# A change to a kernel

A Trainium2 kernel in raw Bass. Each change is traced through the code before it is run; then its result is given, and at the end why.

## The inputs

From the reference program:

~~~python
D_MODEL = 1024
BATCH = 1
SEQ = 256
DEPTH = 2
HEAD_DIM = 64
HGRN_WIDTH = D_MODEL // 4
HGRN_HEADS = HGRN_WIDTH // HEAD_DIM
HGRN_KEY_DIM = HEAD_DIM
HGRN_VAL_DIM = HEAD_DIM
HGRN_KEY_WIDTH = HGRN_HEADS * HGRN_KEY_DIM
HGRN_CHUNK = 64
ATTN_WIDTH = 3 * D_MODEL // 8
ATTN_HEADS = ATTN_WIDTH // HEAD_DIM
DILATED_PAIRS = ((128, 1), (512, 4), (2048, 16))
ATTN_BLOCK = 128
NUM_BUCKETS = 32
MAX_DISTANCE = 2048
SSM_WIDTH = D_MODEL - HGRN_WIDTH - ATTN_WIDTH
SSM_HEADS = SSM_WIDTH // HEAD_DIM
SSM_GROUPS = 2
SSM_STATE = 128
SSM_CONV = 4
SSM_CHUNK = 64
SSM_CONV_CH = SSM_WIDTH + 2 * SSM_GROUPS * SSM_STATE
MIX_WIDTH = HGRN_WIDTH + ATTN_WIDTH + SSM_WIDTH
IN_SIZES = (HGRN_KEY_WIDTH, HGRN_KEY_WIDTH, HGRN_WIDTH, HGRN_WIDTH, ATTN_WIDTH, ATTN_WIDTH, ATTN_WIDTH, SSM_WIDTH, SSM_CONV_CH, SSM_HEADS)
IN_COLS = 2 * HGRN_KEY_WIDTH + 2 * HGRN_WIDTH + 3 * ATTN_WIDTH + SSM_WIDTH + SSM_CONV_CH + SSM_HEADS
PEER_HEADS = 8
PEER_NKEYS = 128
PEER_DKEY = 128
def setup_inputs(seed=0):
    out = dict(first_inputs(seed))
    for name, value in second_inputs(seed + 1).items():
        if name != "x":
            out[name + "_2"] = value
    return out
def setup_inputs(seed=0):
    import zlib
    import numpy as np
    out = dict(_drawn_inputs(seed))
    spreads = {}
    factors = {'hgrn_norm_w': 5.056,
     'q_norm_w': 8.0,
     'k_norm_w': 8.0,
     'rel_bias': 2.783,
     'ssm_d': 4.402,
     'ffn_norm_w': 8.0,
     'ret_gn_2': 8.0,
     'sg_ln_2': 8.0,
     'norm_xa_2': 8.0,
     'norm_mem_2': 8.0,
     'norm_ffn_2': 3.745,
     'final_norm_2': 2.852}
    for name, (base, spread) in spreads.items():
        noise = np.random.default_rng([zlib.crc32(name.encode()), seed]).standard_normal(out[name].shape)
        drawn = base * np.exp(spread * noise) if base else spread * noise
        out[name] = jnp.asarray(drawn.astype(out[name].dtype))
    for name, factor in factors.items():
        out[name] = (out[name] * factor).astype(out[name].dtype)
    return out
~~~

## The kernel

This version passes the check below. Parts that the changes do not touch are left out, as marked.

~~~python
from collections import defaultdict
from contextlib import ExitStack, contextmanager
import numpy as np
import concourse.bass as bass
from concourse import mybir
ALU = mybir.AluOpType
ACT = mybir.ActivationFunctionType
AX = mybir.AxisListType
F32 = mybir.dt.float32
F32R = mybir.dt.float32r
U32 = mybir.dt.uint32
P = 128
T = 256
D = 1024
TT = T // P
KD = D // P
# ... lines 17 to 21 left out
HG_HEADS, AT_HEADS, SS_HEADS = 4, 6, 6
# ... lines 23 to 41 left out
STAGES = 4
GATES = T * NKEYS // 2
HELD = BLOCKS // 2
# ... lines 45 to 52 left out
OUT_SLOTS = 3
HELD_SLOTS = 4
BACK = {15 + 2 * k: k for k in range(8)}
IN2 = 3 * 256 + 2 * 256 + 2 * 512 + 512 + 3 * D
RET_HEADS, RET_V = 4, 128
D_FF = 2816
KF = D_FF // P
HYBRID_BLOCKS = [
    ("w_in", 0, KD, 0, 512), ("w_in", 0, KD, 512, 256), ("w_in", 0, KD, 768, 512), ("w_in", 0, KD, 1280, 512),
    ("w_in", 0, KD, 2560, 512), ("w_in", 0, KD, 3072, 390), ("w_in", 0, KD, 1792, 512), ("w_in", 0, KD, 2304, 256),
# ... lines 63 to 68 stand in the diff
        return [((l, "k", pair, n), "xa_k_2", l, 4 * n, 4, 256 * pair, 256) for n in range(2)]
    def values(l, half):
        return [((l, "v", half, n), "xa_v_2", l, 2 * n, 2, 512 * half, 512) for n in range(4)]
    chunks = []
    for l in range(DEPTH):
        def columns4(tag, src, c0):
            chunks.extend(((l, *tag, n), src, l, 4 * n, 4, c0, 256) for n in range(2))
        def rows2(tag, src, n, c0):
            chunks.append(((l, *tag), src, l, 2 * n, 2, c0, 512))
# ... lines 78 to 84 left out
        for half in range(2):
# ... lines 86 to 89 left out
        for half, n in ((0, 0), (0, 1), (1, 0), (1, 1), (0, 2), (0, 3), (1, 2), (1, 3)):
# ... lines 91 to 95 left out
        for half in range(2):
# ... lines 97 to 103 left out
        for half in range(2):
# ... lines 105 to 112 left out
CHUNKS = second_chunks()
AT = {c[0]: g for g, c in enumerate(CHUNKS)}
COLUMNS = {"w_in": IN1, "w_out": D, "peer_w_query": D, "w_in_2": IN2, "w_a_out_2": D, "w_b_out_2": D, "w_c_out_2": D,
# ... lines 116 to 133 left out
class Steps:
    def __init__(self, before=None):
        self.known = before
        self.marks, self.per, self.turns, self.semaphores = {}, {}, {}, {}
class Program:
# ... lines 139 to 141 left out
    def count(self, name=None, stream=None):
        counted = stream or self.own_name
        self.counts[counted] += 1
        if name:
            name = self.named(name)
            assert name not in self.steps.marks, name
            self.steps.marks[name] = (counted, [(loop, base[counted]) for loop, _, base in self.path],
                                      self.counts[counted])
        return self.steps.semaphores[counted], 16 if stream else 1
    def mark(self, name):
        self.steps.marks[self.named(name)] = (self.own_name, [(loop, base[self.own_name]) for loop, _, base in self.path],
                                              self.counts[self.own_name])
# ... lines 154 to 164 left out
        self.steps.turns[name] = turns
# ... lines 166 to 176 left out
        semaphore = self.steps.semaphores[counted]
        if known is None:
            return semaphore, 1
        mine = {name: i for name, i, _ in self.path}
# ... lines 181 to 197 left out
    def at(self, name, back=0):
        if self.steps.known is None:
            return self.steps.semaphores["dma_start"], 1
        marks = self.steps.known.marks
        if self.named(name) in marks:
            return self.value(*marks[self.named(name)], back)
        last = [f"{name}@hybrid{DEPTH - 1}"]
        return self.value(*marks[next(k for k in (name, *last) if k in marks)], back)
    def mine(self, lag=0):
        loops = [(loop, base[self.own_name]) for loop, _, base in self.path]
        return self.value(self.own_name, loops, self.counts[self.own_name] - lag)
# ... lines 209 to 233 left out
        at = 2 * (T + P) + REL + n * P
# ... lines 235 to 238 left out
        at = h * (T + P)
# ... lines 240 to 242 left out
    at = 4 * (T + P)
# ... lines 244 to 248 left out
    return {"common": common, "hybrid_const": hybrid, "second_const": second}
def build(nc, dram, out, steps):
    ctx = ExitStack()
    with ctx:
        def sb(name, shape, dt=F32):
            return ctx.enter_context(nc.sbuf_tensor(name, shape, dt))
        for name in ("vector", "scalar", "tensor", "pool", *(f"dma_w{n}" for n in range(RAW_SLOTS)), "dma_down0", "dma_down1", "dma_up0",
                     "dma_up1", "dma_start", "dma_const", "dma_params", "dma_bias_out", "dma_bias_in", "dma_out", "dma_spill", "dma_back", *(f"dma_late{n}" for n in range(STAGES))):
            steps.semaphores[name] = ctx.enter_context(nc.semaphore(name))
        X = sb("x_res", [P, TT, D])
        with nc.sbuf_tensor("h_t", [P, KD, T], F32) as HT:
            pass
        HT_LO = sb("h_t_lo", [P, KD, T], F32R)
        with nc.sbuf_tensor("ring_lo", [P, RAW_SLOTS, CHUNK_SIZE], F32R) as RAW_LO:
            pass
        RING = sb("ring", [P, 2, 4096])
        RAW = RING[:, :, :].rearrange("p a (b n) -> p (a b) n", n=CHUNK_SIZE)
        COMMON = sb("common_sb", [P, N_COMMON])
        with nc.sbuf_tensor("hot_second0", [P, GROUP, 2, P], F32R) as HOT2_EVEN:
            pass
        with nc.sbuf_tensor("h_t_expert", [P, KD, T], F32R) as HT_EXPERT:
            pass
        PHASE = sb("phase_sb", [P, max(N_PHASE_CONST, KD * T)])
# ... lines 272 to 274 left out
        with nc.sbuf_tensor("one_hot", [P, 3072], F32) as ONE:
            pass
        with nc.sbuf_tensor("hot_first", [P, 2, GROUP, P], F32R) as HOT1, \
                nc.sbuf_tensor("hot_mask", [P, GROUP, P], F32) as MASK:
            pass
        with nc.sbuf_tensor("out_hi", [P, OUT_SLOTS, D], F32R) as OUT_HI:
# ... lines 281 to 287 left out
        with nc.sbuf_tensor("out_lo", [P, OUT_SLOTS, D], F32R) as OUT_LO:
# ... lines 289 to 291 left out
        with nc.sbuf_tensor("arena", [P, 32768], F32) as ARENA:
            pass
        with ExitStack() as second:
# ... lines 295 to 300 left out
            W_HI = over("w_hi", [P, HI_SLOTS, CHUNK_SIZE])
# ... lines 302 to 305 left out
        with nc.sbuf_tensor("held_lo", [P, HELD, 512], F32R) as HELD_LO:
            pass
        DOWN_HI, DOWN_LO = sb("down_hi", [P, 2, 2 * D], F32R), sb("down_lo", [P, 2, 2 * D], F32R)
        UP_HI, UP_LO = sb("up_hi", [P, 2, 2 * D], F32R), sb("up_lo", [P, 2, 2 * D], F32R)
        with nc.sbuf_tensor("hk_t", [P, 2, T], F32) as HK, nc.sbuf_tensor("gate_parts", [P, T, 2], F32R) as PARTS, \
                nc.sbuf_tensor("late_b", [P, 2, GROUP * 64], F32) as LATE_B:
            pass
        with nc.sbuf_tensor("held_hi", [P, HELD_SLOTS, 512], F32R) as HELD_HI:
            pass
        HT_HI = sb("h_t_hi", [P, KD, T], F32R)
        PS = ctx.enter_context(nc.psum_tensor("ps", [P, 8, 512], F32))
# ... lines 317 to 331 left out
        SCR = split(SCR_, "p (t d) -> p t d", t=TT)
# ... lines 333 to 345 left out
        (MIX, BIAS, DT, DC, CD, HANK, QKT, SUM, RISE, GRAM, CROSS, RESET), _ = carve(
            mix_at, TT * D, AT_HEADS * (T + P), 6 * T, T, TT * 64, AT_HEADS * T, 6 * T, 2 * T, 2 * T, 4 * T, 2 * T, 2 * T)
# ... lines 348 to 360 left out
        SC = split(SC, "p (t c n) -> p t c n", t=TT, c=HC)
# ... lines 362 to 371 left out
        (SPAR, _, MT, MK, MV, _, Z3, YA, QKVG, ZG, GT, MER, QKR, QKT2, DM, MEMW), _ = carve(
            after_scr, N_SPAR, KD * T, KD * T, KD * T, TT * D, HI_SLOTS * CHUNK_SIZE, N_Z3, 2 * T, TT * 1536,
            TT * 512, TT * 3 * D, TT * D, TT * 512, 4 * T, 4 * (T + P), DEPTH * KD)
# ... lines 375 to 383 left out
        QKVG, ZG, GT, QKR, R, VN, YC = (split(a, "p (t n) -> p t n", t=TT) for a in (QKVG, ZG, GT, QKR, R, VN, YC))
# ... lines 385 to 392 left out
        def hpar(name, a=0, b=None):
            o, n = HYBRID_PARAMS[name]
            return HPAR[:, o + a:o + (n if b is None else b)]
# ... lines 396 to 398 left out
        def weight_block(sp, blocks, tag, l, j):
            name, k0, k, c0, w = blocks[j]
            if j >= 2:
                sp.e.wait_ge(*sp.at(f"{tag}{j - 2}_mm"))
            for half in range(2):
                kk = k // 2
                first = half * kk
                view = ring(j, k, w)[:, first:first + kk, :]
                cols = COLUMNS[name]
# ... lines 408 to 413 stand in the diff
                ap = bass.AP(tensor=dram["peer_down"].tensor, offset=l * (NKEYS * NKEYS * D) + b * (2 * P * D),
                             ap=[[D, P], [P * D, 2], [1, D]])
                view = RING[:, slot, 0:n].rearrange("p (j n) -> p j n", j=2)
            else:
                ap = bass.AP(tensor=dram["peer_up"].tensor, offset=l * (NKEYS * NKEYS * D) + b * (2 * D),
                             ap=[[NKEYS * D, P], [1, n]])
                view = RING[:, slot, n:2 * n]
            sp.e.dma_start(view, ap).then_inc(*sp.count(name, f"dma_{which}{slot}"))
# ... lines 422 to 446 left out
        def norm_scalar(a, tag, src, ready):
            for name in ready:
                a.e.wait_ge(*a.at(name))
            for t in range(TT):
                a.e.activation(SCR[:, t, :], src[:, t, :], ACT.Square, accum_out=STAT[:, 48 + t:49 + t]) \
                    .then_inc(*a.count(f"{tag}_sq{t}"))
            a.e.wait_ge(*a.at(f"{tag}_ms"))
            a.e.activation(STAT[:, 52:54], STAT[:, 50:52], ACT.Sqrt).then_inc(*a.count(f"{tag}_sd"))
        def norm_vector(v, tag, src):
            v.e.wait_ge(*v.at(f"{tag}_sq1"))
            v.e.tensor_scalar(STAT[:, 50:52], STAT[:, 48:50], 1.0 / D, EPS, ALU.mult, ALU.add) \
                .then_inc(*v.count(f"{tag}_ms"))
            v.e.wait_ge(*v.at(f"{tag}_sd"))
            v.e.reciprocal(STAT[:, 54:56], STAT[:, 52:54]).then_inc(*v.count())
            v.e.wait_ge(*v.mine())
            for t in range(TT):
                v.e.tensor_scalar(SCR[:, t, :], src[:, t, :], STAT[:, 54 + t:55 + t], None, ALU.mult) \
                    .then_inc(*v.count(f"{tag}_xn{t}"))
        def spin(pe, n, bank):
            for _ in range(n):
                pe.e.matmul(PS[:, bank, 0:T], IDENT, COMMON[:, 0:T], start=True, stop=True)
        def turn_tensor(pe, tag, src, nk, ready, free=(), turns=0):
            for name in free:
                pe.e.wait_ge(*pe.at(name))
            spin(pe, turns, 7)
            for t in range(TT):
                pe.e.wait_ge(*pe.at(ready[t]))
                for k0 in range(0, nk, 4):
                    kn = min(4, nk - k0)
                    for k in range(k0, k0 + kn):
                        m = pe.e.transpose(PS[:, 4 + 2 * t + k0 // 4, (k - k0) * P:(k - k0 + 1) * P],
                                           src[:, t, k * P:(k + 1) * P], IDENT)
                    m.then_inc(*pe.count(f"{tag}_t{t}{k0 // 4}"))
        def turn_vector(v, tag, dst, nk, weight):
            for t in range(TT):
                for k0 in range(0, nk, 4):
                    kn = min(4, nk - k0)
                    v.e.wait_ge(*v.at(f"{tag}_t{t}{k0 // 4}"))
                    src = PS[:, 4 + 2 * t + k0 // 4, 0:kn * P].rearrange("p (k n) -> p k n", k=kn)
                    to = dst[:, k0:k0 + kn, t * P:(t + 1) * P]
                    name = f"{tag}_done" if t == TT - 1 and k0 + 4 >= nk else None
                    if weight is None:
                        v.e.tensor_copy(to, src).then_inc(*v.count(name))
                    else:
                        w = weight[:, k0:k0 + kn].unsqueeze(2).broadcast_to([P, kn, P])
                        v.e.tensor_tensor(to, src, w, ALU.mult).then_inc(*v.count(name))
        def product(pe, tag, blocks, j, kind, src, bank, free=(), first=True, last=True):
            _, _, k, _, w = blocks[j]
            pe.e.wait_ge(*pe.at(f"{tag}{j}_in"))
            for name in free:
                pe.e.wait_ge(*pe.at(name))
            W = ring(j, k, w)
            if kind == "tokens":
                for t in range(TT):
                    for c0 in range(0, w, 512):
                        cw = min(512, w - c0)
                        b = bank + (t if w <= 512 else 2 * t + c0 // 512)
                        for kc in range(k):
                            m = pe.e.matmul(PS[:, b, 0:cw], src[:, kc, t * P:(t + 1) * P], W[:, kc, c0:c0 + cw],
                                            start=first and kc == 0, stop=last and kc == k - 1)
            else:
                for c in range(-(-w // P)):
                    cw = min(P, w - c * P)
                    for kc in range(k):
                        m = pe.e.matmul(PS[0:cw, bank + c // 2, (c % 2) * T:(c % 2 + 1) * T],
                                        W[:, kc, c * P:c * P + cw], src[:, kc, :], start=kc == 0, stop=kc == k - 1)
            m.then_inc(*pe.count(f"{tag}{j}_mm"))
        def block_pieces(block):
            _, _, _, c0, w = block
            n = TT * w // 256 if c0 < 2560 else -(-w // P)
            return [(i, i == n - 1) for i in range(n)]
        def product_piece(pe, blocks, j, kind, n):
            _, _, k, _, w = blocks[j]
# ... lines 520 to 549 left out
        def hybrid_scalar(a, l):
# ... lines 551 to 558 left out
            for t in range(TT):
                a.e.activation(HV[:, t, :], PS[:, 2 + t, 0:HG_W], ACT.Copy).then_inc(*a.count("h1_ev" if t else None))
# ... lines 561 to 570 left out
            def tokens_out(j):
                _, _, _, c0, w = HYBRID_BLOCKS[j]
                a.e.wait_ge(*a.at(f"h{j}_mm"))
                for t in range(TT):
                    a.e.activation(U[:, t, c0 - 768:c0 - 768 + w], PS[:, 2 * (j % 2) + t, 0:w], ACT.Copy) \
                        .then_inc(*a.count(f"h{j}_ev" if t else None))
            def channels_out(j):
                a.e.wait_ge(*a.at(f"h{j}_mm"))
# ... lines 579 to 595 left out
            for s in (0, 64):
                a.e.activation(grams[s:s + 32, :, :, s + 32:s + 64],
                               PS[s:s + 32, 6:8, :].rearrange("p i (n t) -> p i n t", t=P)[:, :, :, s + 32:s + 64],
                               ACT.Copy).then_inc(*a.count("merge32" if s else None))
# ... lines 600 to 611 left out
            a.e.activation(DT[0:SS_HEADS, 0, :], PS[0:SS_HEADS, 3, T:2 * T], ACT.Copy).then_inc(*a.count("h5_ev"))
# ... lines 613 to 616 left out
            a.e.activation(STAT[0:SS_HEADS, 56:57], hpar("a_log")[0:SS_HEADS], ACT.Exp).then_inc(*a.count("dt_log"))
# ... lines 618 to 624 left out
            for n in range(5):
                a.e.wait_ge(*a.at(f"pt{n}"))
                w = min(4, 18 - 4 * n) * P
                a.e.activation(PT.rearrange("p h k t -> p (h k t)")[:, n * 512:n * 512 + w], PS[:, 4 + n % 4, 0:w],
                               ACT.Copy).then_inc(*a.count(f"pt{n}_ev"))
            tokens_out(6)
            a.e.wait_ge(*a.at("conv"))
            for c in range(CONV_TILES):
                a.e.activation(XC[:, c, :], XC[:, c, :], ACT.Silu, bias=hpar("conv_b", c, c + 1)) \
                    .then_inc(*a.count(f"xc{c}"))
            tokens_out(7)
            a.e.wait_ge(*a.mine())
# ... lines 637 to 645 stand in the diff
                    h = 4 * (j - 10) + 2 * b
                    a.e.activation(PQ[:, h:h + 2, :].rearrange("p h t -> p (h t)"), PS[:, 2 * (j % 2) + b, :],
                                   ACT.Copy).then_inc(*a.count(f"h{j}_ev" if b else None))
            for t in range(TT):
                a.e.wait_ge(*a.at(f"key_mm{t}"))
                for b in range(4):
                    to = SC[:, t, :, :].rearrange("p (h c) n -> p h c n", c=2)[:, 4 * (b % 2):4 * (b % 2) + 4, b // 2, :]
                    a.e.activation(to, PS[:, 4 * t + b, :].rearrange("p (h n) -> p h n", h=4), ACT.Copy) \
# ... lines 654 to 671 left out
            def gates_high(s):
                if s // 2 >= STAGES and s % 2 == 0:
                    a.e.wait_ge(*a.at(f"late_out{s // 2 - STAGES}"))
                a.e.wait_ge(*a.at(f"sum{s}"))
                a.e.activation(early_gates(s), gate_sums(s, 0, 0), ACT.Copy).then_inc(*a.count())
                a.e.activation(late_of(s), gate_sums(s, 0, 1), ACT.Copy).then_inc(*a.count(f"high{s}"))
# ... lines 678 to 694 left out
            def high(which, slot, name):
                to = DOWN_HI if which == "down" else UP_HI
                a.e.activation(to[:, slot, :], raw(which, slot), ACT.Copy).then_inc(*a.count(name))
            def up_high(b, j):
# ... lines 699 to 703 left out
                a.e.activation(OUT_HI[:, out_slot(b, j), :], up_raw(b, j), ACT.Copy).then_inc(*a.count(f"up_hi{b}{j}"))
            for b in range(HELD):
# ... lines 706 to 708 left out
                if b + 1 in SPLIT:
# ... lines 710 to 713 left out
                    a.e.activation(held_slot(b + 1), act_of(b + 1), ACT.Copy).then_inc(*a.count(f"held_hi{b + 1}"))
                    up_high(b + 1, 1)
                if b == HELD - 10:
                    a.e.activation(HT_EXPERT[:, :, :], HT[:, :, :], ACT.Copy).then_inc(*a.count("ht_hi"))
                if b in (HELD - 7, HELD - 4):
                    slot = int(b == HELD - 4)
                    a.e.wait_ge(*a.at("out_mm151"))
                    a.e.wait_ge(*a.at(f"down_in{HELD + slot}"))
# ... lines 722 to 727 left out
            def coef_high(b, name):
                a.e.activation(COEF_HI[:, b, :], GELU[:, b, :], ACT.Copy).then_inc(*a.count(name))
# ... lines 730 to 767 left out
        def hybrid_tensor(pe, l):
# ... lines 769 to 777 left out
            def piece(j, n):
                i, last = block_pieces(HYBRID_BLOCKS[j])[n]
                if n == 0:
                    pe.e.wait_ge(*pe.at(f"h{j}_in"))
                    pe.e.wait_ge(*pe.at(f"h{j - 2}_ev"))
                m = product_piece(pe, HYBRID_BLOCKS, j, "channels" if j in (4, 5) else "tokens", i)
                if last:
                    m.then_inc(*pe.count(f"h{j}_mm"))
# ... lines 786 to 899 left out
            for h in range(AT_HEADS):
                v = [U[:, t, 1024 + HEAD * h:1024 + HEAD * (h + 1)] for t in range(TT)]
                o = slice(h * HEAD, (h + 1) * HEAD)
# ... lines 903 to 907 left out
            spin(pe, 7, 3)
            pe.e.wait_ge(*pe.at("dec_bc"))
            pe.e.wait_ge(*pe.at("xdt"))
            for h in range(SS_HEADS):
                o = slice(h * HEAD, (h + 1) * HEAD)
                pe.e.matmul(PS[:, 0, o], DEC[:, h, 0:P], XDT[:, 0, o], start=True, stop=True)
                pe.e.matmul(PS[:, 1, o], DEC[:, h, P:T], XDT[:, 0, o], start=True, stop=False)
# ... lines 915 to 927 stand in the diff
                for h in range(PEER_HEADS):
                    for c in range(2):
                        r = 64 * c
                        m = pe.e.matmul(PS[:, 4 * t + 2 * c + h // 4, (h % 4) * P:(h % 4 + 1) * P],
                                        PQ[r:r + 64, h, t * P:(t + 1) * P], KEYS[r:r + 64, :], start=True, stop=True)
                m.then_inc(*pe.count(f"key_mm{t}"))
            def out_half(b, coefficients, j, first):
                for t in range(TT):
                    for half in range(2):
                        at = 2 * D + j * D + half * 512
                        m = pe.e.matmul(PS[:, 2 * t + half, :], coefficients[:, t * P:(t + 1) * P],
                                        RING[:, b, at:at + 512], start=first, stop=False, skip_group_check=True)
# ... lines 940 to 978 left out
            for b in range(HELD):
                for j in range(2):
                    if b in SPLIT:
                        pe.e.wait_ge(*pe.at(f"held_lo{b}"))
                        pe.e.wait_ge(*pe.at(f"up_lo{b}{j}"))
                        for t in range(TT):
                            o = slice(j * T + t * P, j * T + (t + 1) * P)
                            hi, lo = held_slot(b)[:, o], HELD_LO[:, b, o]
                            for half in range(2):
                                c = slice(half * 512, (half + 1) * 512)
                                w_hi, w_lo = OUT_HI[:, out_slot(b, j), c], OUT_LO[:, out_slot(b, j), c]
                                for x, w in ((hi, w_hi), (hi, w_lo), (lo, w_hi)):
                                    m = pe.e.matmul(PS[:, 2 * t + half, :], x, w, start=False, stop=False,
                                                    skip_group_check=True)
# ... lines 993 to 1043 left out
        def hybrid_vector(v, l):
# ... lines 1045 to 1179 left out
            v.e.tensor_reduce(STAT[:, 6:12], SCORE1, AX.X, ALU.max, negate=True).then_inc(*v.count())
# ... lines 1181 to 1186 left out
            v.e.tensor_reduce(STAT[:, 0:6], SCORE0, AX.X, ALU.max, negate=True).then_inc(*v.count("at_max"))
# ... lines 1188 to 1222 left out
            for h in range(SS_HEADS):
# ... lines 1224 to 1226 left out
                v.e.scalar_tensor_tensor(DEC[:, h, T:T + P], row[:, P:T], CD[:, 1, h:h + 1], mask[:, T:T + P],
                                         ALU.subtract, ALU.add) \
                    .then_inc(*v.count("dec" if h == SS_HEADS - 1 else None))
            v.e.wait_ge(*v.at("xs_t"))
            for t in range(TT):
# ... lines 1232 to 1234 left out
                v.e.tensor_tensor(XSK[:, t, :].rearrange("p (h d) -> p h d", d=HEAD), x,
                                  bc(hpar("d_skip"), HEAD), ALU.mult).then_inc(*v.count("xdt" if t else None))
# ... lines 1237 to 1241 left out
                    .then_inc(*v.count("at_mix" if t else None))
            v.e.wait_ge(*v.at("dec_exp"))
            v.e.wait_ge(*v.at("bc"))
            for g in range(GROUPS):
# ... lines 1246 to 1251 stand in the diff
                    .then_inc(*v.count("ss_read" if t else None))
            v.e.wait_ge(*v.mine())
            v.e.wait_ge(*v.at("z_silu"))
            v.e.tensor_tensor(XSK, XSK, SZ, ALU.mult).then_inc(*v.count())
# ... lines 1256 to 1258 left out
            v.e.tensor_reduce(STAT[:, 16:20], XDT.rearrange("p t (g n) -> p (t g) n", g=GROUPS), AX.X, ALU.add) \
                .then_inc(*v.count())
            rstd("ss", 4, SS_W // GROUPS, 16, 24)
            for t in range(TT):
                v.e.tensor_tensor(MIX[:, t, HG_W + AT_W:D].rearrange("p (g n) -> p g n", g=GROUPS),
# ... lines 1264 to 1274 stand in the diff
            def gates_low(s):
                v.e.wait_ge(*v.at(f"high{s}"))
                v.e.tensor_tensor(early_gates(s), gate_sums(s, 1, 0), early_gates(s), ALU.add).then_inc(*v.count())
                v.e.tensor_tensor(late_of(s), gate_sums(s, 1, 1), late_of(s), ALU.add).then_inc(*v.count(f"low{s}"))
# ... lines 1279 to 1318 left out
            def low(which, slot, name):
                hi, lo = (DOWN_HI, DOWN_LO) if which == "down" else (UP_HI, UP_LO)
                v.e.tensor_tensor(lo[:, slot, :], raw(which, slot), hi[:, slot, :].bitcast(F32), ALU.subtract) \
                    .then_inc(*v.count(name))
            for b in range(HELD):
                if b + 1 in SPLIT:
                    up_low(b + 1, 0)
                    v.e.wait_ge(*v.at(f"held_hi{b + 1}"))
                    v.e.tensor_tensor(HELD_LO[:, b + 1, :], act_of(b + 1), held_slot(b + 1).bitcast(F32),
                                      ALU.subtract).then_inc(*v.count(f"held_lo{b + 1}"))
# ... lines 1329 to 1335 left out
                if b in (HELD - 7, HELD - 4):
                    slot = int(b == HELD - 4)
                    v.e.wait_ge(*v.at(f"down_hi_first{slot}"))
# ... lines 1339 to 1373 left out
        def add_to_x(v, tag, blocks, js):
            for j in js:
                c0 = blocks[j][3]
                v.e.wait_ge(*v.at(f"{tag}{j}_mm"))
                for t in range(TT):
                    x = X[:, t, c0:c0 + 512]
                    v.e.tensor_tensor(x, PS[:, 2 * (j % 2) + t, :], x, ALU.add) \
                        .then_inc(*v.count(f"{tag}{j}_ev" if t else None))
        def top_keys(v, t):
# ... lines 1383 to 1435 left out
            v.e.tensor_tensor(U1, C, ROW, ALU.subtract).then_inc(*v.count())
# ... lines 1437 to 1445 left out
            for c in range(2):
# ... lines 1447 to 1453 left out
                v.e.tensor_reduce(HKR[:, t, c, :], E3, AX.X, ALU.add).then_inc(*v.count())
# ... lines 1455 to 1481 left out
        def load_chunk(sp, g):
            _, src, l, k0, k, c0, w = CHUNKS[g]
            if g >= RAW_SLOTS:
                sp.e.wait_ge(*sp.at(f"c{g - RAW_SLOTS}_mm"))
            cols = COLUMNS[src]
            ap = bass.AP(tensor=dram[src].tensor, offset=l * (ROWS.get(src, D) * cols) + k0 * P * cols + c0,
                         ap=[[cols, P], [P * cols, k], [1, w]])
            sp.e.dma_start(RAW[:, g % RAW_SLOTS, :].rearrange("p (k w) -> p k w", w=w), ap) \
                .then_inc(*sp.count(f"c{g}_in", f"dma_w{g % RAW_SLOTS}"))
        def split_scalar(a, g):
            a.e.wait_ge(*a.at(f"c{g}_in"))
            if g >= HI_SLOTS:
                a.e.wait_ge(*a.at(f"c{g - HI_SLOTS}_mm"))
            a.e.activation(W_HI[:, g % HI_SLOTS, :], RAW[:, g % RAW_SLOTS, :], ACT.Copy).then_inc(*a.count(f"c{g}_hi"))
        def split_vector(v, g):
            v.e.wait_ge(*v.at(f"c{g}_hi"))
            v.e.tensor_tensor(RAW_LO[:, g % RAW_SLOTS, :], RAW[:, g % RAW_SLOTS, :],
# ... lines 1499 to 1506 stand in the diff
                    .then_inc(*a.count(f"{tag}_sq{t}{half}"))
        def norm_root(a, tag):
            a.e.wait_ge(*a.at(f"{tag}_ms"))
            a.e.activation(STAT[:, 52:54], STAT[:, 50:52], ACT.Sqrt).then_inc(*a.count(f"{tag}_sd"))
        def norm_high(a, tag):
            for t, half in PIECES:
                a.e.wait_ge(*a.at(f"{tag}_m{t}{half}"))
                a.e.activation(HT_HI[:, 4 * half:4 * half + 4, t * P:(t + 1) * P],
                               HT[:, 4 * half:4 * half + 4, t * P:(t + 1) * P], ACT.Copy) \
                    .then_inc(*a.count(f"{tag}_h{t}{half}"))
        def norm_scale(v, tag):
            v.e.wait_ge(*v.at(f"{tag}_sq11"))
            v.e.tensor_tensor(STAT[:, 50:52], STAT[:, 44:46], STAT[:, 46:48], ALU.add).then_inc(*v.count())
            v.e.wait_ge(*v.mine())
            v.e.tensor_scalar(STAT[:, 50:52], STAT[:, 50:52], 1.0 / D, EPS, ALU.mult, ALU.add) \
                .then_inc(*v.count(f"{tag}_ms"))
            v.e.wait_ge(*v.at(f"{tag}_sd"))
            v.e.reciprocal(STAT[:, 54:56], STAT[:, 52:54]).then_inc(*v.count())
            v.e.wait_ge(*v.mine())
            for t, half in PIECES:
                o = slice(half * 512, (half + 1) * 512)
                v.e.tensor_scalar(SCR[:, t, o], X[:, t, o], STAT[:, 54 + t:55 + t], None, ALU.mult) \
                    .then_inc(*v.count(f"{tag}_xn{t}{half}"))
        def norm_turn(pe, tag, banks, free=()):
            for name in free:
                pe.e.wait_ge(*pe.at(name))
            for t, half in PIECES:
                pe.e.wait_ge(*pe.at(f"{tag}_xn{t}{half}"))
                for k in range(4):
# ... lines 1536 to 1542 stand in the diff
                v.e.tensor_tensor(HT[:, 4 * half:4 * half + 4, t * P:(t + 1) * P],
                                  PS[:, banks[t] + half, :].rearrange("p (k n) -> p k n", k=4), w, ALU.mult) \
                    .then_inc(*v.count(f"{tag}_m{t}{half}"))
# ... lines 1546 to 1552 stand in the diff
            low(*PIECES[0])
            scaled(*PIECES[2])
            low(*PIECES[1])
            scaled(*PIECES[3])
            low(*PIECES[2])
            low(*PIECES[3])
        def add_half(v, name, bank, half, last):
            v.e.wait_ge(*v.at(last))
            for t in range(TT):
                x = X[:, t, half * 512:(half + 1) * 512]
# ... lines 1563 to 1604 left out
        def second_scalar(a):
# ... lines 1606 to 1611 left out
            def out_of_bank(to, bank, name, func=ACT.Copy):
                a.e.activation(to, PS[:, bank, :], func).then_inc(*a.count(name))
# ... lines 1614 to 1623 left out
            def mem_high(l, ready):
                for t, half in PIECES:
                    o = (slice(None), slice(4 * half, 4 * half + 4), slice(t * P, (t + 1) * P))
                    a.e.wait_ge(*a.at(ready(t, half)))
                    a.e.activation(MT_HI[o], MT[o], ACT.Copy).then_inc(*a.count(f"mt{l}_h{t}{half}"))
            for l in range(DEPTH):
# ... lines 1630 to 1657 left out
                for j in MIXED:
# ... lines 1659 to 1670 left out
                    if j == 13:
                        a.e.wait_ge(*a.at(f"conv{l}"))
                        a.e.activation(YA_HI[:, :, :], YA, ACT.Copy).then_inc(*a.count(f"ya{l}_hi"))
                    if j == 14:
                        upto(l, "s", 13, 3)
                        for t in range(TT):
                            o = (slice(None), slice(0, 4), slice(t * P, (t + 1) * P))
                            a.e.wait_ge(*a.at(f"rr{l}_m{t}"))
                            a.e.activation(BRANCH_HI[o], RT[o], ACT.Copy).then_inc(*a.count(f"rr{l}_h{t}"))
# ... lines 1680 to 1684 left out
                    to, c0, func = ((QKVG, 0, ACT.Copy) if j == 6 else (QKVG, 512, ACT.Copy) if j == 7 else
# ... lines 1686 to 1773 left out
        def second_tensor(pe):
            HEAD_IN = (HT_HI, HT_LO)
            def channels(key, bank, x=HEAD_IN, free=()):
                g, n = AT[key], key[-1]
                pe.e.wait_ge(*pe.at(f"c{g}_lo"))
                for name in free:
                    pe.e.wait_ge(*pe.at(name))
                hi, lo = chunk_view(g, 256, W_HI[:, g % HI_SLOTS, :]), chunk_view(g, 256, RAW_LO[:, g % RAW_SLOTS, :])
# ... lines 1782 to 1787 left out
                m.then_inc(*pe.count(f"c{g}_mm"))
            def tokens(key, bank, k0, first, last, x=HEAD_IN, free=()):
                g = AT[key]
                pe.e.wait_ge(*pe.at(f"c{g}_lo"))
                for name in free:
                    pe.e.wait_ge(*pe.at(name))
                hi, lo = chunk_view(g, 512, W_HI[:, g % HI_SLOTS, :]), chunk_view(g, 512, RAW_LO[:, g % RAW_SLOTS, :])
# ... lines 1795 to 1801 left out
                m.then_inc(*pe.count(f"c{g}_mm"))
# ... lines 1803 to 1821 left out
            for l in range(DEPTH):
# ... lines 1823 to 1946 left out
                def heads(h):
                    wait(f"ptx{l}{h}_ev", f"v{l}{h // 2}_ev")
# ... lines 1949 to 2012 left out
        def branch(pe, l, tag, half, n, bank, first, last, x, free):
            g = AT[l, tag, half, n]
            pe.e.wait_ge(*pe.at(f"c{g}_lo"))
            for name in free:
                pe.e.wait_ge(*pe.at(name))
            hi, lo = chunk_view(g, 512, W_HI[:, g % HI_SLOTS, :]), chunk_view(g, 512, RAW_LO[:, g % RAW_SLOTS, :])
# ... lines 2019 to 2024 left out
            m.then_inc(*pe.count(f"c{g}_mm"))
        def second_vector(v):
# ... lines 2027 to 2035 left out
            def center(tag, src, dst, n, at):
# ... lines 2037 to 2051 left out
                for i in range(n):
                    v.e.tensor_scalar(dst(i), src(i), MER[:, 0, 640 + 2 * i:641 + 2 * i],
                                      STAT[:, sd + i:sd + i + 1], ALU.subtract, ALU.mult).then_inc(*v.count())
# ... lines 2055 to 2079 left out
            for l in range(DEPTH):
# ... lines 2081 to 2091 left out
                v.e.wait_ge(*v.at(f"ax{l}_ev"))
# ... lines 2093 to 2108 left out
                v.e.wait_ge(*v.at(f"ab{l}_ev"))
# ... lines 2110 to 2121 left out
                v.e.wait_ge(*v.at(f"s{l}6_ev"))
# ... lines 2123 to 2130 left out
                for t in range(TT):
                    to = QKR[:, t, :].rearrange("p (g c n) -> p g c n", g=8, c=2)
# ... lines 2133 to 2137 left out
                for t in range(TT):
                    v.e.wait_ge(*v.at(f"rq{l}_t{t}"))
                    v.e.tensor_copy(QKT2[:, :, t * P:(t + 1) * P], PS[:, 4 + t, :].rearrange("p (k n) -> p k n", k=4)) \
                        .then_inc(*v.count(f"rq{l}_{t}"))
# ... lines 2142 to 2147 left out
                v.e.wait_ge(*v.at(f"s{l}9_ev"))
# ... lines 2149 to 2157 left out
                v.e.wait_ge(*v.at(f"s{l}8_ev"))
# ... lines 2159 to 2167 left out
                v.e.wait_ge(*v.at(f"ya{l}_hi"))
                v.e.tensor_tensor(BRANCH_LO[:, 0:2, :], YA, YA_HI[:, :, :].bitcast(F32), ALU.subtract) \
                    .then_inc(*v.count(f"ya{l}_lo"))
# ... lines 2171 to 2176 left out
                for t in range(TT):
                    o = (slice(None), slice(0, 4), slice(t * P, (t + 1) * P))
                    v.e.wait_ge(*v.at(f"rr{l}_h{t}"))
                    v.e.tensor_tensor(BRANCH_LO[:, 2:6, t * P:(t + 1) * P], RT[o], BRANCH_HI[o].bitcast(F32),
                                      ALU.subtract).then_inc(*v.count(f"rr{l}_l{t}"))
# ... lines 2182 to 2188 left out
                def gated(n, half, *key):
                    upto(l, *key)
                    v.e.wait_ge(*v.at(done(l, *key)))
                    v.e.wait_ge(*v.at(f"s{l}{10 + 2 * n + half}_ev"))
# ... lines 2193 to 2201 left out
                def merged_low(half, *key):
                    upto(l, *key)
                    for t in range(TT):
                        o = (slice(None), slice(4 * half, 4 * half + 4), slice(t * P, (t + 1) * P))
                        v.e.wait_ge(*v.at(f"mg{l}_h{t}{half}"))
                        v.e.tensor_tensor(HT_LO[o], PS[:, MERGE_BANKS[half] + t, :].rearrange("p (k n) -> p k n", k=4),
                                          HT_HI[o].bitcast(F32), ALU.subtract).then_inc(*v.count(f"mg{l}_l{t}{half}"))
# ... lines 2209 to 2223 left out
                def softmax(h, *key):
# ... lines 2225 to 2227 left out
                    v.e.tensor_reduce(STAT[:, c:c + 2], PS[:, 4 + h, :].rearrange("p (t m) -> p t m", t=TT),
                                      AX.X, ALU.max, negate=True).then_inc(*v.count())
# ... lines 2230 to 2263 left out
                for n in range(D_FF // 256):
# ... lines 2265 to 2272 left out
                    v.e.tensor_tensor(wide(FF_LO[:, 2 * n:2 * n + 2, :]), FF[:, n % 2, :],
                                      wide(FF_HI[:, 2 * n:2 * n + 2, :]).bitcast(F32), ALU.subtract) \
# ... lines 2275 to 2280 left out
        def _(eng):
            sp = Program(eng, "sync", steps)
            eng.dma_start(X[:, :, :], dram["x"].rearrange("b (t p) d -> p (b t) d", p=P)) \
                .then_inc(*sp.count(None, "dma_start"))
            eng.dma_start(COMMON[:, :], dram["common"]).then_inc(*sp.count(None, "dma_start"))
            eng.dma_start(PHASE[0:BUCKETS, 0:REL], dram["hybrid_const"][0:BUCKETS, 2 * (T + P):2 * (T + P) + REL]) \
                .then_inc(*sp.count(None, "dma_start"))
            eng.dma_start(STAT[0:BUCKETS, 0:AT_HEADS], dram["rel_bias"]).then_inc(*sp.count(None, "dma_start"))
            eng.dma_start(LB[:, 0:4], dram["lower_bounds"]).then_inc(*sp.count("start_in", "dma_start"))
# ... lines 2290 to 2300 stand in the diff
                    peer_block(sp, "down", b, b, l, f"down_in{b}")
                    peer_block(sp, "up", b, b, l, f"up_in{b}")
                for b in range(2, HELD + 2):
                    sp.e.wait_ge(*sp.at(f"act_mm{b - 2}"))
                    peer_block(sp, "down", b, b % 2, l, f"down_in{b}")
                    i = b - 2 - LEAD
                    for n in range(LATE_BY[i - 1] if i > 0 else 0, LATE_BY[i] if i >= 0 else 0):
                        sp.e.wait_ge(*sp.at(f"low{2 * n + 1}"))
                        sp.e.dma_start(late_gates[:, n * GROUP * 64:(n + 1) * GROUP * 64], late_stage(n)) \
                            .then_inc(*sp.count(f"late_out{n}", f"dma_late{n % STAGES}"))
                for b in range(2, HELD):
                    for j in range(2):
                        sp.e.wait_ge(*sp.at(f"up_lo{b - 2}{j}" if b - 2 in SPLIT else f"out_mm{b - 2}{j}"))
                        ap = bass.AP(tensor=dram["peer_up"].tensor, offset=l * (NKEYS * NKEYS * D) + b * (2 * D) + j * D,
                                     ap=[[NKEYS * D, P], [1, D]])
# ... lines 2316 to 2342 left out
        def _(eng):
# ... lines 2344 to 2347 left out
            eng.dma_start(bias_rows, SCR[0:AT_HEADS, 0, 0:REL]).then_inc(*p.count("bias_out", "dma_bias_out"))
# ... lines 2349 to 2351 left out
        def _(eng):
# ... lines 2353 to 2365 left out
        def _(eng):
# ... lines 2367 to 2375 left out
        def _(eng):
# ... lines 2377 to 2392 left out
            eng.tensor_tensor(LB[:, 10:12], LB[:, 6:8], LB[:, 6:8], ALU.subtract).then_inc(*v.count())
            eng.tensor_tensor(LB[:, 12:14], LB[:, 6:8], LB[:, 8:10], ALU.add).then_inc(*v.count())
            v.e.wait_ge(*v.mine())
            eng.tensor_tensor(LB[:, 12:14], LB[:, 12:14], LB[:, 6:8], ALU.subtract).then_inc(*v.count())
# ... lines 2397 to 2407 left out
def layouts(i):
# ... lines 2409 to 2419 left out
    parts = {
        "attn_norm": columns(i["attn_norm_w"]), "ffn_norm": columns(i["ffn_norm_w"]),
        "mix_norm": columns(np.concatenate([np.tile(i["hgrn_norm_w"], (1, HG_HEADS)),
# ... lines 2423 to 2439 left out
def kernel(**inputs):
# ... lines 2441 to 2443 left out
    def program(steps):
        nc = bacc.Bacc("TRN2", target_bir_lowering=False, num_devices=1, dynamic_dma_scratch_size=4096)
        dram = {k: nc.dram_tensor(f"in_{k}", v.shape, F32, kind="ExternalInput").ap() for k, v in arrays.items()}
# ... lines 2447 to 2454 left out
~~~

## The check

Each version is built for the chip and then run in the instruction-level simulator with its race detector on. The run must end, and the outputs must be finite and agree with the reference within bounds. A version can fail by a data race, a semaphore race, a deadlock, NaN or inf, wrong values, a read of memory that it has not written, or a refusal by the build. The simulator fills memory that was never written with NaN and refuses most reads of bytes that still belong to an earlier tile.

## Change 1, to the kernel above

~~~diff
--- before.py
+++ after.py
@@ -63,6 +63,7 @@
     ("w_out", 0, KD, 0, 512), ("w_out", 0, KD, 512, 512),
     ("peer_w_query", 0, KD, 0, 512), ("peer_w_query", 0, KD, 512, 512),
 ]
+FIRST_SPLIT = 8
 HI_SLOTS, RAW_SLOTS, CHUNK_SIZE = 4, 8, 1024
 def second_chunks():
     def keys(l, pair):
@@ -408,6 +409,56 @@
                 ap = bass.AP(tensor=dram[name].tensor, offset=l * (D * cols) + (k0 + first) * P * cols + c0,
                              ap=[[cols, P], [P * cols, kk], [1, w]])
                 sp.e.dma_start(view, ap).then_inc(*sp.count(f"{tag}{j}_in" if half else None, f"dma_w{j % 2}"))
+        def split_block(sp, l, j, n):
+            name, _, _, c0, w = HYBRID_BLOCKS[j]
+            cols, slot = COLUMNS[name], 4 * (j % 2) + n
+            ap = bass.AP(tensor=dram[name].tensor, offset=l * (D * cols) + 2 * n * P * cols + c0,
+                         ap=[[cols, P], [P * cols, 2], [1, w]])
+            sp.e.dma_start(RAW[:, slot, :].rearrange("p (k w) -> p k w", w=w), ap) \
+                .then_inc(*sp.count(f"h{j}c{n}_in", f"dma_w{slot}"))
+        def front_hi(j, n):
+            slot = (4 * (j - FIRST_SPLIT) + n) % 6
+            return (OUT_HI, OUT_LO)[slot // 3][:, slot % 3, :]
+        def front_high(a, j, *ns):
+            for n in ns:
+                g = 4 * (j - FIRST_SPLIT) + n
+                a.e.wait_ge(*a.at(f"h{j}c{n}_in"))
+                if g >= 6:
+                    a.e.wait_ge(*a.at(f"h{FIRST_SPLIT + (g - 6) // 4}c{(g - 6) % 4}_mm"))
+                a.e.activation(front_hi(j, n), RAW[:, 4 * (j % 2) + n, :], ACT.Copy).then_inc(*a.count(f"h{j}c{n}_hi"))
+        def front_low(v, j, *ns):
+            for n in ns:
+                v.e.wait_ge(*v.at(f"h{j}c{n}_hi"))
+                slot = 4 * (j % 2) + n
+                v.e.tensor_tensor(RAW_LO[:, slot, :], RAW[:, slot, :], front_hi(j, n).bitcast(F32), ALU.subtract) \
+                    .then_inc(*v.count(f"h{j}c{n}_lo"))
+        def front_tokens(pe, j, tag, x):
+            for n in range(4):
+                pe.e.wait_ge(*pe.at(f"{tag}_l1{n // 2}"))
+                pe.e.wait_ge(*pe.at(f"h{j}c{n}_lo"))
+                hi, lo = (w.rearrange("p (k w) -> p k w", w=512) for w in (front_hi(j, n), RAW_LO[:, 4 * (j % 2) + n, :]))
+                for t in range(TT):
+                    o = slice(t * P, (t + 1) * P)
+                    for kc in range(2):
+                        for i, (y, w) in enumerate(((x[0], hi), (x[0], lo), (x[1], hi))):
+                            m = pe.e.matmul(PS[:, 2 * (j % 2) + t, :], y[:, 2 * n + kc, o], w[:, kc, :],
+                                            start=n == 0 and kc == 0 and i == 0, stop=n == 3 and kc == 1 and i == 2)
+                m.then_inc(*pe.count(f"h{j}c{n}_mm"))
+            pe.mark(f"h{j}_mm")
+        def front_channels(pe, j, tag, x):
+            for n in range(4):
+                pe.e.wait_ge(*pe.at(f"{tag}_l1{n // 2}"))
+                pe.e.wait_ge(*pe.at(f"h{j}c{n}_lo"))
+                hi, lo = (w.rearrange("p (k w) -> p k w", w=512) for w in (front_hi(j, n), RAW_LO[:, 4 * (j % 2) + n, :]))
+                for c in range(4):
+                    for kc in range(2):
+                        for i, (w, y) in enumerate(((hi, x[0]), (hi, x[1]), (lo, x[0]))):
+                            m = pe.e.matmul(PS[:, 2 * (j % 2) + c // 2, (c % 2) * T:(c % 2 + 1) * T],
+                                            w[:, kc, c * P:(c + 1) * P], y[:, 2 * n + kc, :],
+                                            start=n == 0 and c % 2 == 0 and kc == 0 and i == 0,
+                                            stop=n == 3 and kc == 1 and i == 2, skip_group_check=True)
+                m.then_inc(*pe.count(f"h{j}c{n}_mm"))
+            pe.mark(f"h{j}_mm")
         def peer_block(sp, which, b, slot, l, name=None):
             n = 2 * D
             if which == "down":
@@ -637,9 +688,19 @@
             a.e.activation(SZ, U[:, :, 1408:1792], ACT.Silu).then_inc(*a.count("z_silu"))
             a.e.wait_ge(*a.at("dec"))
             a.e.activation(SCORE, SCORE, ACT.Exp).then_inc(*a.count("dec_exp"))
+            front_high(a, 8, 0, 1, 2, 3)
+            front_high(a, 9, 0, 1)
             a.e.wait_ge(*a.at("ss_ms"))
             a.e.activation(STAT[:, 24:28], STAT[:, 16:20], ACT.Sqrt).then_inc(*a.count("ss_sd"))
-            norm_scalar(a, "n2", X, ["h9_ev"])
+            norm_high(a, "mx")
+            front_high(a, 9, 2, 3)
+            front_high(a, 10, 0, 1)
+            norm_squares(a, "n2", ["h8_x0", "h8_x1", "h9_x0", "h9_x1"], 0)
+            front_high(a, 10, 2, 3)
+            norm_squares(a, "n2", ["h8_x0", "h8_x1", "h9_x0", "h9_x1"], 1)
+            norm_root(a, "n2")
+            norm_high(a, "n2")
+            front_high(a, 11, 0, 1, 2, 3)
             for j in (10, 11):
                 a.e.wait_ge(*a.at(f"h{j}_mm"))
                 for b in range(2):
@@ -915,13 +976,13 @@
                 m = pe.e.matmul(PS[:, 1, o], DEC[:, h, T:T + P], XDT[:, 1, o], start=False, stop=True)
             m.then_inc(*pe.count("ss_out"))
             turn_tensor(pe, "mx", MIX, KD, ["mix", "mix"], turns=11)
-            pe.e.wait_ge(*pe.at("mx_done"))
-            for j in (8, 9):
-                product(pe, "h", HYBRID_BLOCKS, j, "tokens", HT, 2 * (j % 2), ["ss_read"])
-            turn_tensor(pe, "n2", SCR, KD, ["n2_xn0", "n2_xn1"], turns=9)
-            pe.e.wait_ge(*pe.at("n2_done"))
-            for j in (10, 11):
-                product(pe, "h", HYBRID_BLOCKS, j, "channels", HT, 2 * (j % 2), [f"h{j - 2}_ev"])
+            pe.e.wait_ge(*pe.at("ss_read"))
+            front_tokens(pe, 8, "mx", (HT_HI, HT_LO))
+            front_tokens(pe, 9, "mx", (HT_HI, HT_LO))
+            spin(pe, 7, 7)
+            norm_turn(pe, "n2", (4, 6))
+            front_channels(pe, 10, "n2", (HT_HI, HT_EXPERT))
+            front_channels(pe, 11, "n2", (HT_HI, HT_EXPERT))
             pe.e.wait_ge(*pe.at("h11_ev"))
             pe.e.wait_ge(*pe.at("params_in"))
             for t in range(TT):
@@ -1246,6 +1307,7 @@
                 d = DEC[:, 3 * g:3 * g + 3, :]
                 v.e.tensor_tensor(d, d, PS[:, 4 + 3 * g, 0:T + P].unsqueeze(1).broadcast_to([P, 3, T + P]),
                                   ALU.mult).then_inc(*v.count("dec_bc" if g else None))
+            front_low(v, 8, 0, 1, 2)
             v.e.wait_ge(*v.at("ss_out"))
             for t in range(TT):
                 v.e.tensor_tensor(XSK[:, t, :], PS[:, t, 0:SS_W], XSK[:, t, :], ALU.add) \
@@ -1264,11 +1326,20 @@
                                   XSK[:, t, :].rearrange("p (g n) -> p g n", g=GROUPS),
                                   bc(STAT[:, 24 + 2 * t:26 + 2 * t], SS_W // GROUPS), ALU.mult) \
                     .then_inc(*v.count("mix" if t else None))
-            turn_vector(v, "mx", HT, KD, hpar("mix_norm"))
-            add_to_x(v, "h", HYBRID_BLOCKS, (8, 9))
-            v.e.wait_ge(*v.mine())
-            norm_vector(v, "n2", X)
-            turn_vector(v, "n2", HT, KD, hpar("ffn_norm"))
+            norm_low(v, "mx", (4, 6), hpar("mix_norm"))
+            front_low(v, 8, 3)
+            front_low(v, 9, 0, 1, 2, 3)
+            def add(j):
+                v.e.wait_ge(*v.at(f"h{j}_mm"))
+                for t in range(TT):
+                    x = X[:, t, (j - 8) * 512:(j - 7) * 512]
+                    v.e.tensor_tensor(x, PS[:, 2 * (j % 2) + t, :], x, ALU.add).then_inc(*v.count(f"h{j}_x{t}"))
+            add(8)
+            front_low(v, 10, 0, 1, 2, 3)
+            add(9)
+            norm_scale(v, "n2")
+            norm_low(v, "n2", (4, 6), hpar("ffn_norm"), HT_EXPERT)
+            front_low(v, 11, 0, 1, 2, 3)
             for t in range(TT):
                 top_keys(v, t)
             choice_gates(v)
@@ -1499,8 +1570,10 @@
                               W_HI[:, g % HI_SLOTS, :].bitcast(F32), ALU.subtract).then_inc(*v.count(f"c{g}_lo"))
         def wide(ap):
             return ap.rearrange("p k t -> p (k t)")
-        def norm_squares(a, tag, ready):
+        def norm_squares(a, tag, ready, only=None):
             for t, half in PIECES:
+                if only not in (None, half):
+                    continue
                 a.e.wait_ge(*a.at(ready[2 * half + t]))
                 o = slice(half * 512, (half + 1) * 512)
                 a.e.activation(SCR[:, t, o], X[:, t, o], ACT.Square, accum_out=STAT[:, 44 + 2 * half + t:45 + 2 * half + t]) \
@@ -1536,7 +1609,7 @@
                     m = pe.e.transpose(PS[:, banks[t] + half, k * P:(k + 1) * P],
                                        SCR[:, t, half * 512 + k * P:half * 512 + (k + 1) * P], IDENT)
                 m.then_inc(*pe.count(f"{tag}_t{t}{half}"))
-        def norm_low(v, tag, banks, weight):
+        def norm_low(v, tag, banks, weight, to=HT_LO):
             def scaled(t, half):
                 v.e.wait_ge(*v.at(f"{tag}_t{t}{half}"))
                 w = weight[:, 4 * half:4 * half + 4].unsqueeze(2).broadcast_to([P, 4, P])
@@ -1546,7 +1619,7 @@
             def low(t, half):
                 o = (slice(None), slice(4 * half, 4 * half + 4), slice(t * P, (t + 1) * P))
                 v.e.wait_ge(*v.at(f"{tag}_h{t}{half}"))
-                v.e.tensor_tensor(HT_LO[o], HT[o], HT_HI[o].bitcast(F32), ALU.subtract) \
+                v.e.tensor_tensor(to[o], HT[o], HT_HI[o].bitcast(F32), ALU.subtract) \
                     .then_inc(*v.count(f"{tag}_l{t}{half}"))
             scaled(*PIECES[0])
             scaled(*PIECES[1])
@@ -2290,11 +2363,20 @@
             for l in sp.layers("hybrid", DEPTH):
                 sp.e.wait_ge(*sp.at("hybrid_start"))
                 for j in range(len(HYBRID_BLOCKS)):
-                    weight_block(sp, HYBRID_BLOCKS, "h", l, j)
+                    if j < FIRST_SPLIT:
+                        weight_block(sp, HYBRID_BLOCKS, "h", l, j)
                     if j == 0:
                         sp.e.wait_ge(*sp.at("bias_mm"))
                         sp.e.dma_start(PHASE[:, 0:N_HYBRID_CONST], dram["hybrid_const"]) \
                             .then_inc(*sp.count("phase_in", "dma_const"))
+                    if j < FIRST_SPLIT:
+                        continue
+                    for n in range(4):
+                        if j < FIRST_SPLIT + 2:
+                            sp.e.wait_ge(*sp.at(f"h{j - 2}_mm"))
+                        else:
+                            sp.e.wait_ge(*sp.at(f"h{j - 2}c{n}_mm"))
+                        split_block(sp, l, j, n)
                 n = len(HYBRID_BLOCKS)
                 for b in range(2):
                     sp.e.wait_ge(*sp.at(f"h{n - 2 + b}_mm"))
~~~

### Trace

1. The hunks, in diff order.
- `FIRST_SPLIT = 8`: blocks 8 to 11 (w_out, peer_w_query) get a new path.
- `split_block`, `front_hi`, `front_high`, `front_low`, `front_tokens`, `front_channels`: they touch RAW/RAW_LO slots 0 to 7, six OUT_HI/OUT_LO slots, PSUM banks 0 to 3, and semaphores `dma_w0` to `dma_w7`.
- Scalar: the n2 `norm_scalar` becomes `norm_high`, `norm_squares`, `norm_root` with `front_high` calls between.
- Tensor: `product` for 8 to 11 and the n2 `turn_tensor` are replaced; `spin(pe, 7, 7)` and `norm_turn` use banks 4 to 7.
- Vector: `turn_vector`, `add_to_x`, `norm_vector` become `norm_low`, `add`, `norm_scale`, `front_low`.
- `norm_squares` gains `only`; `norm_low` gains `to`, and n2 passes HT_EXPERT.
- Sync: blocks 8 to 11 are loaded as four chunks each on `dma_w{slot}`.

2. Chunk sizes and aliases. A chunk is 2 × 512 = 1024 floats, one RAW slot; RING holds 2 × 4096 = 8 such slots. `ring_lo` is released just before RING is made, so RAW_LO aliases RAW and `front_low` subtracts in place, same element for element, after `h{j}c{n}_hi`. HT likewise aliases HT_LO, so mx `norm_low` works in place after `mx_h`, which closes the scalar's read of HT.

3. Does n2 need HT afterwards? `HT_EXPERT[:, :, :], HT[:, :, :]` at b == HELD - 10 reads HT later. With `to=HT_EXPERT` the low part leaves HT whole. HT_EXPERT shares its start with PHASE; the mask reads in DEC precede this on vector, with `v.mine()` waits between. Where HPAR lies is among the left-out lines, so whether `hpar("ffn_norm")` shares those bytes is not settled here.

4. Slots of `front_hi`. g = 4(j-8)+n, slot g % 6. g = 0 to 5 need no wait; g = 6 (h9c2) waits `h8c0_mm`, g = 11 (h10c3) waits `h9c1_mm`, g = 15 (h11c3) waits `h10c1_mm`. The formula names the chunk six earlier each time. What else the OUT_HI/OUT_LO bytes carry is partly in left-out lines.

5. Can the engines wait in a ring? Scalar gets through g 0 to 5, then `ss_ms`, then `norm_high` mx, which needs vector's `mx_m`. Vector runs `front_low(v, 8, 0, 1, 2)` whose inputs are already made, then mx `norm_low`, then 8/3. Tensor then finishes h8; h8c0 and h8c1 free g 6 and 7; vector's low of 9 follows.
Scalar's 10/0,1 needs h8c2, h8c3. Squares of half 0 need `h8_x1`, from `add(8)` placed before `front_low(v, 10, ...)`. 10/2,3 needs h9c0, h9c1. Squares of half 1 need `add(9)`, which vector reaches after low 10. `front_high(a, 11, ...)` needs h10c0, h10c1, which need n2 low, which needs `norm_high(a, "n2")` placed earlier. There is no cycle.

6. PSUM banks. h8 uses banks 0 and 1 after `ss_read`; h9 uses 2 and 3. h10 reuses 0 and 1: the removed `h8_ev` wait is replaced by `n2_l10`, which vector increments after `add(8)` and `add(9)` and after `n2_sq11`, itself behind `h9_x1`. Spin on bank 7 follows `mx_l11`, which is behind vector's read of that bank. Each bank pair is covered.

7. Accumulation flags in `front_channels`: start only for c even, kc 0, n 0. It clears the whole bank's bits; the odd c's columns then have clear bits, so its first matmul overwrites. The Trainium skill states exactly that for disjoint columns with `first_mm` only on the first matmul in the bank. For n > 0 both accumulate. Correct.

8. Norm sums: `only` 0 emits sq00 and sq10, `only` 1 the other two; STAT 44 to 47 are all written before `norm_scale`, which waits `sq11`. X written by `add` is read again through `sq11`, so dropping `v.mine()` costs nothing.

9. The DMA semaphores. `weight_block` posts both halves on `dma_w{j % 2}`: j = 6 on `dma_w0`, j = 7 on `dma_w1`. `split_block` posts on `dma_w{slot}`, slot = 4(j%2)+n: h8 on `dma_w0` to `dma_w3`, h9 on `dma_w4` to `dma_w7`. So h8c1 shares `dma_w1` with block 7. Is block 7 landed when h8c1 is issued?

10. Sync's order: block 7 waits `h5_mm` and issues two DMAs; then j = 8 waits `h{j - 2}_mm`, that is `h6_mm`, for every n, and issues c0, c1, c2, c3. Sync nowhere waits for `h7_in` or `h7_mm` before c1.
In the first layer blocks 1, 3, 5, 7 bring `dma_w1` to 32, 64, 96, 128, and `h7_in` is the value 128. h8c1 then takes it to 144. With block 7 having landed only part, for example 112 plus 16 from h8c1, the wait on 128 passes.

11. Does an order close it? Being on the same queue does not: the Trainium skill says that completion is not FIFO per issuing engine, and that two DMAs in flight on one semaphore can let a wait pass early. Before the change, block 8 used only `dma_w0` (block 6 consumed) and block 9 used `dma_w1` only behind `h7_mm`.
Only tensor's `piece` could close it, if it waited `h7_in` before the last piece of block 6. That schedule is left out; `piece` waits at `n == 0` of its own block, and scalar evacuates 6 before 7, so the natural order puts `h6_mm` before the `h7_in` wait.

12. Other shared semaphores: c0 on `dma_w0` follows `h6_mm`, hence `h6_in`. h10 chunks on `dma_w0` to `dma_w3` wait `h8c{n}_mm`, and h11's wait `h9c{n}_mm`. Peer loads wait `h10_mm` and `h11_mm`, both given by `pe.mark`. Those close.

13. Forecast: the one printed path without an ordering line is h8c1 on `dma_w1` while block 7 may still be in flight there. The wait on `h7_in` can be met by different increments, a semaphore race ahead of any resulting stale read of RAW. The residual doubts are the unseen tensor piece order and the unseen aliases of OUT_HI and HPAR.

Verdict before the run: it fails with a semaphore race (chance of passing: 27 in 100).

### Result

The version failed with a semaphore race.

~~~text
SemaphoreRace: SP (I-85) increments semaphore 105:dma_w1 from 128 to 144 and is not ordered after PE (I-5672)'s wait for it >= 128, which can be met by SP (I-80) (incremented it to 112), SP (I-81) (incremented it to 128) and also by SP (I-81) (incremented it to 128) and this update: on hardware the wait may pass after either.
~~~

## Trying a fix

Steps 9 and 10 found it. SP (I-80) and (I-81) are block 7's halves, reaching 112 and 128; SP (I-85) is `h8c1`, reaching 144; PE (I-5672) waits for `h7_in`. SP must wait for `h7_in` before issuing `h8c1`, ordering that increment after both counted ones.

~~~diff
--- before.py
+++ after.py
@@ -2377,4 +2377,6 @@
                         else:
                             sp.e.wait_ge(*sp.at(f"h{j - 2}c{n}_mm"))
+                        if j == FIRST_SPLIT and n == 1:
+                            sp.e.wait_ge(*sp.at("h7_in"))
                         split_block(sp, l, j, n)
                 n = len(HYBRID_BLOCKS)
~~~

SP passes 128 only after both halves of block 7 have landed, so `h8c1` cannot meet the tensor wait early. Block 7 is already issued and its arrival depends on no later SP instruction, so no deadlock is added. Chunks on the other `dma_w` semaphores follow consumption of their predecessors. The remaining risk is a fault hidden by this one, in the aliases of OUT_HI, HT_HI, HT_EXPERT or HPAR; passing is somewhat more likely than not. Chance of passing: 66 in 100.

The patched version passed the check.

The run confirms that with the wait on `h7_in` the race detector and the other checks pass in the simulator; the patched version was not run on a chip. The patch cures the fault. It gives up issuing `h8c1` and the loads after it while block 7 is in flight. Waiting for `h7_mm` there would also order the update, but would hold the loads until the products are done. That PE (I-5672) waits for `h7_in` is likely, since those lines of `piece`'s calls are left out.

## Why change 1 failed

For a wait for at least a count of DMA increments, an increment that the wait did not count must be ordered after that wait or after the increments that it counted. Sync's `h6_mm` gives neither for block 7.

In the kernel before the change, the next user of `dma_w1` was block 9, and `weight_block` held it behind `h7_mm`.

A chip could be harmed too: the Trainium skill's DMA page says that two DMAs in flight on one semaphore can let a wait pass before the data has landed. PE could then multiply stale weights (not run).

The trace in hindsight. The forecast was right. Steps 9 and 10 decided it, and their counts hold.

Step 11 left open the unseen piece order on PE; the result settles that it does not close the race. The patched version settles, for the simulator, the doubts about the OUT_HI and HPAR aliases, which rested on left-out lines.

To carry over. When a change splits a load into chunks and spreads them over existing DMA semaphores, list every load on each semaphore and check that each new one, unless the waits take only the total of both, is issued only after the previous load has landed in full or after the wait for it has passed. A wait that frees the destination buffer, here `h6_mm`, need not do that for the semaphore.
